# A change to a kernel

A Trainium2 kernel in raw Bass. Each change is traced through the code before it is run; then its result is given, and at the end why.

## The inputs

From the reference program:

~~~python
D_MODEL = 1024
BATCH = 1
SEQ = 128
DEPTH = 1
DEC_BATCH = 1
DEC_SEQ = 512
PAST_LEN = 128
GRID_W = 64
HG_HEADS = 4
HG_DK = 128
HG_DV = 128
HG_CHUNK = 64
DA_HEADS = 4
DA_DQK = 64
DA_DV = 2 * DA_DQK
Q_BLOCK = 128
N_EXPERTS = 16
EC_CAPACITY = 2
D_FF_EXPERT = 1024
ROPE_BASE = 10000.0
EPS = 1e-6
HG_W = HG_HEADS * HG_DK
HG_WV = HG_HEADS * HG_DV
DA_WQK = DA_HEADS * 2 * DA_DQK
DA_WV = DA_HEADS * DA_DV
SPLIT_SIZES = (HG_W, HG_W, HG_W, HG_WV, HG_WV, DA_WQK, DA_WQK, DA_WV, 2 * D_MODEL)
N_IN = sum(SPLIT_SIZES)
kernel_name = 'hybrid_hgrn2_diffattn_ec_moe_diffusion_step'
_drawn_inputs = setup_inputs
def setup_inputs(seed: int = 0) -> dict:
    key = jax.random.key(seed)
    ks = jax.random.split(key, 26)
    def nrm(k, shape, s):
        return jax.random.normal(k, shape, jnp.float32) * s
    D = D_MODEL
    return {
        'x_prompt': nrm(ks[0], (BATCH, SEQ, D), 1.0),
        'x_sample': nrm(ks[1], (DEC_BATCH, DEC_SEQ, D), 1.0),
        'cache_k': nrm(ks[2], (DEC_BATCH, DEPTH, PAST_LEN, DA_HEADS, 2, DA_DQK), 1.0),
        'cache_v': nrm(ks[3], (DEC_BATCH, DEPTH, PAST_LEN, DA_HEADS, DA_DV), 1.0),
        'state_hgrn': nrm(ks[4], (DEC_BATCH, DEPTH, 2, HG_HEADS, HG_DK, HG_DV), 0.5),
        'c': nrm(ks[5], (DEC_BATCH, D), 1.0),
        'c_ctx': nrm(ks[6], (D,), 1.0),
        'norm1_w': 1.0 + nrm(ks[7], (DEPTH, D), 0.02),
        'norm2_w': 1.0 + nrm(ks[8], (DEPTH, D), 0.02),
        'w_mod': nrm(ks[9], (DEPTH, D, 6 * D), 0.5 * D ** -0.5),
        'b_mod': nrm(ks[10], (DEPTH, 6 * D), 0.02),
        'w_in': nrm(ks[11], (DEPTH, D, N_IN), D ** -0.5),
        'b_gate': nrm(ks[12], (DEPTH, 2 * D), 0.02),
        'hgrn_lb_logits': nrm(ks[13], (2, DEPTH + 1, HG_W), 0.1),
        'hgrn_norm_w': 1.0 + nrm(ks[14], (DEPTH, HG_HEADS, HG_DV), 0.02),
        'qk_norm_w': 1.0 + nrm(ks[15], (DEPTH, 2, DA_DQK), 0.02),
        'diff_lambda': nrm(ks[16], (DEPTH, 4, DA_DQK), 0.1),
        'diff_subln_w': 1.0 + nrm(ks[17], (DEPTH, DA_DV), 0.02),
        'w_branch_hgrn': nrm(ks[18], (DEPTH, HG_WV, D), HG_WV ** -0.5),
        'w_branch_attn': nrm(ks[19], (DEPTH, DA_WV, D), DA_WV ** -0.5),
        'w_out': nrm(ks[20], (DEPTH, D, D), D ** -0.5),
        'router_w': nrm(ks[21], (DEPTH, D, N_EXPERTS), D ** -0.5),
        'w_exp_gate': nrm(ks[22], (DEPTH, N_EXPERTS, D, D_FF_EXPERT), D ** -0.5),
        'w_exp_up': nrm(ks[23], (DEPTH, N_EXPERTS, D, D_FF_EXPERT), D ** -0.5),
        'w_exp_down': nrm(ks[24], (DEPTH, N_EXPERTS, D_FF_EXPERT, D), D_FF_EXPERT ** -0.5),
    }
def setup_inputs(seed=0):
    import zlib
    import numpy as np
    out = dict(_drawn_inputs(seed))
    spreads = {}
    factors = {'cache_k': 3.467,
     'cache_v': 2.863,
     'state_hgrn': 8.0,
     'norm1_w': 3.01,
     'norm2_w': 8.0,
     'b_gate': 8.0,
     'hgrn_norm_w': 8.0,
     'qk_norm_w': 2.776,
     'diff_lambda': 7.664,
     'diff_subln_w': 25.076}
    for name, (base, spread) in spreads.items():
        noise = np.random.default_rng([zlib.crc32(name.encode()), seed]).standard_normal(out[name].shape)
        drawn = base * np.exp(spread * noise) if base else spread * noise
        out[name] = jnp.asarray(drawn.astype(out[name].dtype))
    for name, factor in factors.items():
        out[name] = (out[name] * factor).astype(out[name].dtype)
    return out
~~~

## The kernel

This version passes the check below. Parts that the changes do not touch are left out, as marked.

~~~python
from contextlib import ExitStack
import concourse.bass as bass
from concourse import mybir
F32 = mybir.dt.float32
F32R = mybir.dt.float32r
U32 = mybir.dt.uint32
U8 = mybir.dt.uint8
I32 = mybir.dt.int32
ALU = mybir.AluOpType
ACT = mybir.ActivationFunctionType
AX_X = mybir.AxisListType.X
P = 128
D = 1024
KD = D // P
NCTX, NLAT, NPAST = 128, 512, 128
T = NCTX + NLAT
NT = T // P
H = 4
DQK = 64
NE = 16
CAP_LAT, CAP_CTX = 2 * NLAT // NE, 2 * NCTX // NE
CAP = CAP_LAT + CAP_CTX
EPS = 1e-6
SCALE = DQK ** -0.5
LAM_INIT = 0.2
LEVELS = 7
C_HQ, C_FF, C_FB, C_HI, C_HG, C_DQ, C_DK, C_DV, C_GL = (512 * i for i in range(9))
TOK = [C_DQ, C_DK, C_DV, C_HI, C_HG]
# ... lines 29 to 35 stand in the diff
    gl_raw = nc.dram_tensor("gl_raw", (16, P, T), F32, kind="Internal").ap()
    w_in, w_mod = A["w_in"][0], A["w_mod"][0]
    x_tile = [A["x_prompt"][0]] + [A["x_sample"][0, i * P:(i + 1) * P, :] for i in range(4)]
    y_tile = [y_prompt[0]] + [y_sample[0, i * P:(i + 1) * P, :] for i in range(4)]
    with ExitStack() as ctx:
# ... lines 41 to 45 left out
        def take(n):
            a = arena[:, top[0]:top[0] + n]
            top[0] += n
            assert top[0] <= N_ARENA, (top[0], N_ARENA)
            return a
        NRAW = 3
        raw = [take(2048) for _ in range(NRAW)]
        o_x = top[0]
        X = take(12544)
        o_vso = top[0]
        v_hg = take(2560).rearrange("p (i n) -> p i n", i=NT)
        sg_flat = take(2560)
        sg = sg_flat.rearrange("p (h i n) -> p h i n", h=H, i=NT)
        oh = sg_flat.rearrange("p (h t) -> p h t", h=H)
        oa = take(2560).rearrange("p (h t) -> p h t", h=H)
        mg = arena[:, o_vso + 2560:o_vso + 7680].rearrange("p (c t) -> p c t", c=8)
        const = take(K_N - 14 * 64 + M8)
        o_st = top[0] - 512
        take(512)
        cols = take(K_COLS)
        ident = const[:, K_ID:K_ID + 128]
# ... lines 67 to 75 left out
        sinT = late(K_SIN, 256).rearrange("p (i e) -> p i e", i=4)
        sel = late(K_SEL, 384).rearrange("p (w n) -> p w n", w=3)
        at = [0]
        def col(n):
            at[0] += n
            return cols[:, at[0] - n:at[0]]
        n1c, n2c = col(8), col(8)
        condf = col(16).rearrange("p (k c) -> p k c", c=2)
        bcol = col(48)
        bgate = col(16)
        hnw = col(4)
# ... lines 87 to 92 stand in the diff
        oml = take(8).rearrange("p (d h) -> p d h", d=2)
        lbt = take(16).rearrange("p (d l h) -> p d l h", d=2, l=2)
        lbs = take(8).rearrange("p (d h) -> p d h", d=2)
        lam = take(4)
        modc = take(96).rearrange("p (q c) -> p q c", c=2)
        A1 = take(16).rearrange("p (k c) -> p k c", c=2)
        A2 = take(16).rearrange("p (k c) -> p k c", c=2)
        ss1, rs1 = take(5), take(5)
        ss2, rs2 = take(5), take(5)
        ones = arena[:, top[0]:top[0] + P]
        ssq, rsq = take(80).rearrange("p (n e) -> p n e", e=8), take(80).rearrange("p (n e) -> p n e", e=8)
        negh = take(8)
        mx = take(2)
        nm, zz = [take(2) for _ in range(2)], [take(2) for _ in range(2)]
        rz = [take(2) for _ in range(3)]
        mix = take(1)
        sso, rso = take(1), take(1)
        ss5, rs5 = take(5), take(5)
        rmx, rzz, rrz = take(5), take(5), take(5)
        o_mrow = top[0]
        mrow = take(512)
        gst = [take(320) for _ in range(2)]
# ... lines 115 to 207 left out
        def bank(b):
            return PS[:, 512 * b:512 * b + 512]
        xpsum = pair(3).rearrange("p (k t) -> p k t", k=KD)[:, :, 0:CAP]
# ... lines 211 to 215 left out
        free = [sem(f"psum_free{n}") for n in range(4)]
# ... lines 217 to 230 left out
        def mod_piece(j, s):
            piece(("mod", j, s), [(0, 512, 4, rows(w_mod, 512 * j, 512, 4 * s, 4))], split=False)
# ... lines 233 to 237 left out
        STEPS = []
        FIRST = (0, 2, 1, 3)
        piece(("mod", 0, 0), [(1024, 512, 2, rows(w_mod, 0, 512, 2, 2))], split=False)
        mod_piece(0, 1)
        for j in FIRST[1:]:
# ... lines 243 to 251 stand in the diff
            piece(("f", h), [(0, 128, 8, rows(w_in, C_FF + 128 * h, 128, 0, 8)), (1024, 128, 8, rows(w_in, C_FB + 128 * h, 128, 0, 8))])
            piece(("q", h), [(0, 128, 8, rows(w_in, C_HQ + 128 * h, 128, 0, 8))])
        def br_piece(b, n):
            w = A[("w_branch_hgrn", "w_branch_attn")[b]][0]
# ... lines 256 to 260 left out
        for g in range(5):
            for s in range(2):
                if (g, s) != (0, 0):
                    piece(("tok", g, s), [(0, 512, 4, rows(w_in, TOK[g], 512, 4 * s, 4))])
# ... lines 265 to 291 left out
        for n in range(10):
            g, s = n // 2, n % 2
            split(*order[n + 2])
            STEPS.append(("tok", g, s))
# ... lines 296 to 299 left out
        STEPS.append(("modc", 9))
# ... lines 301 to 306 left out
        for n in range(-1, NI + 2):
            STEPS.append(("da", n))
            if n - 1 in at_da:
                STEPS.append(("lo", at_da[n - 1]))
            if n in at_da:
                STEPS.append(("hi", at_da[n]))
# ... lines 313 to 329 left out
        for h in range(H):
            todo = projections(h + 1) if h + 1 < H else []
            for lv in range(LEVELS):
# ... lines 333 to 345 left out
                if lv == 0:
# ... lines 347 to 350 left out
                    if h == 0:
                        STEPS.append(("modc", 6))
# ... lines 353 to 373 left out
            else:
                STEPS += [("hi", ("br", 1, 0)), ("kT", h)]
            STEPS.append(("states", h))
            if h + 1 < H:
# ... lines 378 to 380 left out
                else:
                    STEPS.append(("mod", 6 + h))
            else:
                STEPS.append(("lo", ("br", 1, 0)))
                STEPS += [("ol", kt) for kt in range(4, 8)]
                STEPS.append(("hi", ("br", 0, 0)))
# ... lines 387 to 391 left out
        STEPS += [("sqr", H - 1), ("my", 0), ("sqg", H - 1), ("oT", H - 1), ("lo", ("br", 0, 0)), ("my", 1), ("oTe", H - 1)]
        STEPS += [("ol", kt) for kt in range(4)]
        LATE = [4, 5, 10, 11]
        for c in range(8):
# ... lines 396 to 402 left out
            STEPS += [("sum", *p) for p in {0: [(4, 0), (4, 1)], 2: [(4, 2)], 3: [(4, 3)], 4: [(5, 0)], 5: [(5, 1)]}.get(c, ())]
# ... lines 404 to 408 left out
        LAST = (1, 2, 3, 4, 0)
# ... lines 410 to 416 left out
            if 1 <= q <= 3:
                STEPS.append(("hT", q - 1))
        for j in LATE[2:]:
            mod_pieces(j)
# ... lines 421 to 427 stand in the diff
            return 0 if h + 1 < H else 3
        def mrow_of(j):
            return mrow2 if j in (2, 3) else mrow
        for st in STEPS:
            k = st[0]
            if k == "mod":
                j = st[1]
                use(("modrow", j), modpair(j))
            elif k == "g2":
                use(("g2", 10), 1)
            elif k == "modg":
                j = st[1]
                use(("g1", j, 0), modpair(j), 1)
                use(("g1", j, 1), modpair(j), 1, 1)
            elif k == "modc":
                if st[1] == 9:
                    use(("modcol", 9), 2, 1, 1)
                else:
                    use(("modcol", st[1]), colpair(st[1]))
            elif k == "xT":
                use(("xT", st[1]), 3 - st[1] % 2)
            elif k in ("tok", "out") and st[2] == 0:
# ... lines 450 to 502 left out
        def begin(pe, key):
            if USE[key][1]:
                pe.wait_ge(free[USE[key][0]], USE[key][1])
        def wrote(ins, key):
            return ins.then_inc(full[USE[key][0]], USE[key][3])
# ... lines 508 to 512 left out
        s_rused = sem("s_rused")
# ... lines 514 to 519 left out
        s_m0 = sem("s_m0")
        s_cond, s_mrow, s_lbe, s_lame = sem("s_cond"), sem("s_mrow"), sem("s_lbe"), sem("s_lame")
# ... lines 522 to 587 left out
        def landed(eng, key):
            eng.wait_ge(s_raw[RAWNO[key] % NRAW], rawfill[key])
        def rawv(key):
            return raw[RAWNO[key] % NRAW]
# ... lines 592 to 595 left out
        for part in ("hi", "lo"):
# ... lines 597 to 621 left out
        def _(sp):
            small = [
                (cols, A["cols"]),
                (ident, A["const"][:, K_ID:K_ID + 128]),
# ... lines 626 to 631 left out
            def load(n):
# ... lines 633 to 639 left out
                for off, cols, k, src in srcs:
                    dst = raw[n % NRAW][:, off:off + cols * k].rearrange("p (k n) -> p k n", k=k)
                    sp.dma_start(dst, src).then_inc(s_raw[n % NRAW], 16)
            def load_x(i):
                if i >= 4:
                    filled(sp, ("xT", i - 4))
                sp.dma_start(xt[i % 4], x_tile[i]).then_inc(s_x[i % 4], 16)
            def load_brow(j):
                sp.dma_start((brow11 if j == 11 else brow)[0:1, :], A["b_mod"][0:1, 512 * j:512 * j + 512]).then_inc(s_brow11 if j == 11 else s_brow, 16)
            def load_small(dst, src, sig):
                sp.dma_start(dst, src).then_inc(sig, 16)
            load_small(*small[0], s_small)
            load_small(*small[1], s_small)
            sp.dma_start(raw[0][:, 0:1024].rearrange("p (k n) -> p k n", k=2), rows(w_mod, 0, 512, 0, 2)).then_inc(s_m0, 16)
            load(0)
            load(1)
            load_x(0)
            load(2)
            load_x(1)
# ... lines 659 to 666 stand in the diff
                load_small(dst, src, s_late)
            STORES = {("gl", 3): range(0, 4), ("gl", 4): range(4, 8), ("f", 0): range(8, 12), ("q", 0): range(12, 16), ("gl", 5): range(16, 20),
                      ("mod", 6, 0): (20, 21), ("mod", 6, 1): (22, 23), ("mod", 7, 0): (24, 25, 26), ("gl", 7): (27,), ("mod", 4, 0): range(28, 32)}
            out_at = {"nk": RAWNO[("tok", 3, 1)], "nv": RAWNO[("tok", 4, 1)]}
            for n in range(9, len(PIECES) - 1):
# ... lines 672 to 676 left out
                if n == out_at["nv"]:
                    sp.wait_ge(free[USE[("tok", 2, 0)][0]], USE[("tok", 2, 0)][2])
                    sp.dma_start(new_v[0, 0].rearrange("t h d -> t (h d)"), vd[:, 0, :]).then_inc(s_nv, 16)
                if n == RAWNO[("mod", 4, 1)]:
# ... lines 681 to 687 left out
                if n == RAWNO[("mod", 5, 1)]:
# ... lines 689 to 691 left out
                for k in STORES.get(PIECES[n][0], ()):
# ... lines 693 to 708 left out
            def epiece(w, e, k, slot):
                src = w[bass.ds(e, 1), bass.ts(k, 2 * P), :].rearrange("a (k p) n -> p (a k) n", p=P)
                sp.dma_start(eraw[slot].rearrange("p (k n) -> p k n", k=2), src).then_inc(s_er[slot], 16)
# ... lines 712 to 714 left out
            for n in range(8):
                if n == NRE - NRAW:
# ... lines 717 to 719 left out
                    sp.wait_ge(*used[("mod", LATE[-1], 1)])
# ... lines 721 to 740 left out
        def _(pool):
# ... lines 742 to 775 left out
            def fetch(at_):
                g.indirect_dma_start(out=xg[0:CAP, :], out_offset=None, in_=xn_rows,
                                     in_offset=bass.IndirectOffsetOnAxis(ap=at_[0:CAP, 0:1], axis=0)).then_inc(s_gath, 16)
            def gather(e):
                pool.wait_ge(s_xgT, e)
                g.tensor_copy(icur[0:CAP, 0:1], iT[0:CAP, bass.ds(e, 1)]).then_inc(s_icp, 1)
# ... lines 782 to 784 left out
            def scatter(e):
                g.tensor_copy(iscat[0:CAP_LAT, 0:1], iS[0:CAP_LAT, bass.ds(e, 1)]).then_inc(s_icq, 1)
# ... lines 787 to 790 left out
                g.indirect_dma_start(out=y_sample[0], out_offset=bass.IndirectOffsetOnAxis(ap=iscat[0:CAP_LAT, 0:1], axis=0),
                                     in_=ye[0:CAP_LAT, :], in_offset=None, compute_op=ALU.add).then_inc(s_scat, 16)
                g.indirect_dma_start(out=y_prompt[0], out_offset=bass.IndirectOffsetOnAxis(ap=iscatc[0:CAP_CTX, 0:1], axis=0),
                                     in_=ye[CAP_LAT:CAP, :], in_offset=None, compute_op=ALU.add).then_inc(s_scat, 16)
# ... lines 795 to 801 left out
                scatter(e - 2)
            for e in range(NE - 3, NE):
                scatter(e)
        @block.scalar
        def _(act):
            a = nc.scalar
            act.wait_ge(s_small, 32)
            a.activation(cond, condf, ACT.Silu).then_inc(s_cond, 1)
            def square_x(t):
                act.wait_ge(s_x[t % 4], 16 * (t // 4 + 1))
                if t:
                    act.wait_ge(s_sq1, t)
                a.activation(sq1, xt[t % 4], ACT.Square, accum_out=ss1[:, t:t + 1]).then_inc(s_sq1, 1)
            square_x(0)
            def hi(key):
                n, w = SPLITNO[key], width(key)
                landed(act, key)
                if n >= NHL:
                    act.wait_ge(*used[SPLITS[n - NHL]])
                a.activation(hl(key)[0][:, 0:w], rawv(key)[:, 0:w], ACT.Copy).then_inc(s_hi, 1)
            def evac(dst, key, func=ACT.Copy, src=None, **kw):
                filled(act, key)
                release(a.activation(dst, src, func, **kw), key)
# ... lines 825 to 837 left out
            for n, st in enumerate(STEPS):
                k = st[0]
                if k in ("sp", "hi"):
                    hi(st[1])
# ... lines 842 to 860 stand in the diff
                        evac(G1[:, c, 512 * (j - 4):512 * (j - 3)], ("g1", j, c), src=bank(2 * modpair(j) + c))
                elif k == "hf":
                    for kt in range(4 * st[1], 4 * st[1] + 4):
                        act.wait_ge(s_hf, kt + 1)
                        a.activation(act_hi[:, kt, :], xnT[:, kt, :], ACT.Copy).then_inc(s_hh, 1)
                elif k == "tok" and st[2] == 1:
                    g = st[1]
                    for i in range(NT):
                        key = ("tok", g, i)
# ... lines 870 to 874 left out
                        elif g == 2:
                            evac(vd[:, i, :], key, src=bank(i))
                        elif g == 3:
                            evac(v_hg[:, i, :], key, src=bank(i))
                        else:
                            if i == 0:
                                act.wait_ge(s_nk, 16)
                            evac(sg[:, :, i, :], key, ACT.Silu, src=bank(i).rearrange("p (h n) -> p h n", h=H))
                elif k == "qkT":
                    act.wait_ge(s_hl, KD)
                    for i in range(NT):
                        dst = (qT, kT)[st[1]][:, :, P * i:P * i + P]
                        evac(dst, ("qkT", st[1], i), src=bank(6 + i % 2).rearrange("p (h t) -> p h t", h=H))
                elif k == "da":
# ... lines 889 to 902 left out
                    if 0 <= n < NI:
# ... lines 904 to 906 left out
                        evac(ATs[:, 0:nk], ("AT", n), src=pair(2)[:, 0:nk])
# ... lines 908 to 911 left out
                elif k == "f":
# ... lines 913 to 916 left out
                    evac(halves(Fb[:, d, :]), st, ACT.Sigmoid, src=as2(pair(1 - d)))
# ... lines 918 to 941 left out
                elif k == "prep":
# ... lines 943 to 946 left out
                    for d in range(2):
                        for c in range(NT):
                            tok, end = slice(P * c, P * c + P), P * c + (P - 1 if d == 0 else 0)
# ... lines 950 to 974 left out
                elif k == "ol":
                    kt = st[1]
# ... lines 977 to 979 left out
                    if kt < 4:
                        act.wait_ge(free[opair(kt)], USE["oT", kt][2])
                    a.activation(act_hi[:, kt, :], (oh, oa)[kt // 4][:, kt % 4, :], ACT.Copy).then_inc(s_oth, 1)
# ... lines 983 to 1022 left out
            def silu(e):
                act.wait_ge(s_eu, e * 12)
                act.wait_ge(s_aT, e)
                a.activation(aa[0:CAP, :], pair(0)[0:CAP, :], ACT.Silu).then_inc(s_silu, 1)
# ... lines 1027 to 1043 left out
            for n in range(3, 8):
                ehi_first(n)
                if n == 6:
                    act.wait_ge(s_eu, 4)
                    a.activation(aa[0:CAP, :], pair(0)[0:CAP, :], ACT.Silu).then_inc(s_silu, 1)
# ... lines 1049 to 1060 left out
        def _(dve):
# ... lines 1062 to 1073 left out
            def lo(key):
# ... lines 1075 to 1077 left out
                v.tensor_tensor(l_[:, 0:w], rawv(key)[:, 0:w], h_[:, 0:w].bitcast(F32), ALU.subtract).then_inc(s_lo, 1)
            def norm_x(t):
                dve.wait_ge(s_r1, t + 1)
                v.tensor_scalar(xt[t % 4], xt[t % 4], rs1[:, t:t + 1], None, ALU.mult).then_inc(s_xn, 1)
                own(s_xn)
# ... lines 1083 to 1093 left out
            def norm_q(g, i):
# ... lines 1095 to 1101 left out
                release(v.tensor_tensor(q3, bank(i).rearrange("p (g e) -> p g e", g=8), r, ALU.mult), ("tok", g, i))
                read(("tok", g, i))
                dve.wait_ge(free[i // 2], USE[("tok", g, i)][2])
# ... lines 1105 to 1171 left out
            def weighted(j, part):
# ... lines 1173 to 1181 left out
                for kk in (k0, k0 + 1):
                    kt = 4 * s + kk
# ... lines 1184 to 1210 left out
            def modulate_2(q):
# ... lines 1212 to 1217 left out
                release(v.tensor_tensor(h2_, pair(pr).rearrange("p (k t) -> p k t", k=KD), A2[:, :, c:c + 1].broadcast_to([P, KD, P]),
                                        ALU.mult), key)
                read(key)
                v.tensor_tensor(h2_, h2_, modc[:, 24:32, c:c + 1].broadcast_to([P, KD, P]), ALU.add).then_inc(s_h2, 1)
                own(s_h2)
            def best(r):
# ... lines 1224 to 1228 left out
                if r + 1 < CAP_LAT // 8:
# ... lines 1230 to 1235 left out
            norm_x(0)
            def prepare_lambda():
                dve.wait_ge(s_late, 80)
                m32 = mask32.rearrange("p (d l j) -> p d l j", d=2, l=LEVELS)
                for lv in range(1, LEVELS):
                    for x, r in enumerate(HALF):
                        src = m32[r, :, lv, 32 * x:32 * x + 32].rearrange("p d (g b) -> p d g b", b=64 >> lv)
                        link(v.tensor_copy(natural(masks[r, lv - 1, :], lv, True), src))
                link(v.tensor_tensor(ident64, ident[:, 0:64], ident[:, 64:128], ALU.add))
# ... lines 1245 to 1248 left out
            def modulate(kt):
                for c, tok in ((1, slice(P, T)), (0, slice(0, P))):
                    ins = v.tensor_scalar(xnT[:, kt, tok], xnT[:, kt, tok], A1[:, kt, c:c + 1], modc[:, kt, c:c + 1], ALU.mult, ALU.add)
# ... lines 1252 to 1255 left out
            def lo_x(kt):
                dve.wait_ge(s_hh, kt + 1)
                v.tensor_tensor(act_lo[:, kt, :], xnT[:, kt, :], act_hi[:, kt, :].bitcast(F32), ALU.subtract).then_inc(s_hl, 1)
                own(s_hl)
            for n, st in enumerate(STEPS):
                k = st[0]
                if k in ("sp", "lo"):
                    lo(st[1])
                elif k == "modv" or k == "modc" and st[1] not in (6, 7, 8):
                    j = st[1]
                    filled(dve, ("modcol", j))
                    src = bank(2 * colpair(j) + 1)[:, 0:8].rearrange("p (q c) -> p q c", c=2)
                    release(v.tensor_tensor(modc[:, 4 * j:4 * j + 4, :], src, bcol[:, 4 * j:4 * j + 4].unsqueeze(2).broadcast_to([P, 4, 2]),
                                            ALU.add), ("modcol", j))
                    read(("modcol", j))
                    if j in (2, 3):
                        k0 = 4 * (j - 2)
                        link(v.scalar_tensor_tensor(out=A1[:, k0:k0 + 4, :], in0=modc[:, 8 + k0:12 + k0, :], scalar=1.0,
                                                    in1=n1c[:, k0:k0 + 4].unsqueeze(2).broadcast_to([P, 4, 2]), op0=ALU.add, op1=ALU.mult))
                    if j == 8:
                        link(v.scalar_tensor_tensor(out=A2, in0=modc[:, 32:40, :], scalar=1.0,
                                                    in1=n2c.unsqueeze(2).broadcast_to([P, 8, 2]), op0=ALU.add, op1=ALU.mult))
                elif k == "sum":
                    weighted(st[1], st[2])
# ... lines 1280 to 1295 stand in the diff
                    for kt in range(k0 + 1, k0 + 4):
                        modulate(kt)
                        lo_x(kt - 1)
                    lo_x(k0 + 3)
                elif k == "tok" and st[1:] == (0, 0):
                    prepare_lambda()
                elif k == "tok" and st[2] == 1 and st[1] < 2:
# ... lines 1303 to 1373 left out
                elif k == "prep2":
# ... lines 1375 to 1377 left out
                    v.tensor_tensor(QB[:, :, P:T], qh[:, P:T].unsqueeze(1).broadcast_to([P, 2, NLAT]), E[1][:, :, P:T], ALU.mult).then_inc(s_qb, 1)
# ... lines 1379 to 1412 left out
                elif k == "ol":
                    kt = st[1]
                    dve.wait_ge(s_oth, (kt + 4) % 8 + 1)
# ... lines 1416 to 1441 left out
                elif k == "out" and st[2] == 1:
                    dve.wait_ge(s_x1in, 16 * (NT + 1))
                    dve.wait_ge(free[modpair(4)], USE[("g1", 4, 1)][2])
                    for i in range(NT):
                        residual(("out", 0, i), bank(i), i, i, 0)
                elif k == "ot" and st[2] == 1:
                    q = st[1]
                    if q == 0:
                        v.memset(work[0:CTXR.stop, :], -1.0).then_inc(s_work, 1)
                        own(s_work)
                        dve.wait_ge(free[modpair(5)], USE[("g1", 5, 1)][2])
# ... lines 1453 to 1458 left out
                elif k == "aff":
# ... lines 1460 to 1470 left out
                    v.tensor_tensor(aff[:, sl, :], aff[:, sl, :], rrz[:, sl].unsqueeze(2).broadcast_to([P, n_, NE]), ALU.mult).then_inc(s_aff, 1)
# ... lines 1472 to 1479 left out
                elif k == "top":
# ... lines 1481 to 1486 left out
                    v.tensor_copy(idxf[0:NE, 0:CAP_LAT], idxu[0:NE, 0:CAP_LAT]).then_inc(s_gi, 1)
# ... lines 1488 to 1516 left out
            def hidden(e, up_made):
                dve.wait_ge(s_silu, e + 1)
                dve.wait_ge(s_eu, up_made)
                v.tensor_tensor(aa[0:CAP, :], aa[0:CAP, :], pair(1)[0:CAP, :], ALU.mult).then_inc(s_a, 1)
# ... lines 1521 to 1523 left out
            def yout(e, pr=2, first=False):
# ... lines 1525 to 1527 left out
                v.scalar_tensor_tensor(out=ye[0:CAP, :], in0=pair(pr)[0:CAP, :], scalar=gT[0:CAP, bass.ds(e, 1)], in1=G2[0:CAP, :],
# ... lines 1529 to 1574 left out
        def _(pe):
# ... lines 1576 to 1581 left out
            def both(key, k):
                a, b = hl(key)
                return [w[:, 0:width(key)].rearrange("p (k n) -> p k n", k=k) for w in (a, b)]
            def turn_row(j):
# ... lines 1586 to 1593 stand in the diff
                for q in range(KD):
                    ins = t.transpose(pair(USE[("xT", i)][0])[:, P * q:P * q + P], xt[i % 4][:, P * q:P * q + P], ident)
                wrote(ins, ("xT", i))
            def rows_group(kind, g, s):
                key = (kind, g, s)
                pe.wait_ge(s_lo, SPLITNO[key] + 1)
                wh, wl = both(key, 4)
                for i in range(NT):
                    if s == 0:
                        begin(pe, (kind, g, i))
                    for kk in range(4):
                        kt = 4 * s + kk
                        if kind == "tok" and g == 0 and i == 0:
                            pe.wait_ge(s_hl, kt + 1)
                        if kind == "out" and g == 0 and i == 0:
                            pe.wait_ge(s_mgl, kt + 1)
                        tok = slice(P * i, P * i + P)
                        ins = mm3(bank(i), (act_hi[:, kt, tok], act_lo[:, kt, tok]), (wh[:, kk, :], wl[:, kk, :]), kt == 0, kt == 7)
# ... lines 1612 to 1617 stand in the diff
            def columns(pr, wh, wl, a0, nk, split_late=False):
                for b in range(2):
                    ins = column_half(pr, b, wh, wl, a0, nk, split_late and b == 0)
                return ins
            def column_half(pr, b, wh, wl, a0, nk, split_late=False):
                tok = slice(320 * b, 320 * b + 320)
                for kk in range(nk):
                    if split_late:
                        pe.wait_ge(s_otl, 5 + kk)
                    ins = mm3(bank(2 * pr + b)[:, 0:320], (wh[:, kk, :], wl[:, kk, :]),
                              (act_hi[:, a0 + kk, tok], act_lo[:, a0 + kk, tok]), kk == 0, kk == nk - 1)
                return ins
            def scores(n):
                h, i = ITER[n]
                for m in range(2):
                    r = slice(64 * m, 64 * m + 64)
                    begin(pe, ("s", n, m))
                    q = qT[r, h, P * i:P * i + P]
                    if i == 0:
                        ins = t.matmul(pair(m)[:, 0:P], q, kT[r, h, 0:P], start=True, stop=True)
                    else:
                        t.matmul(pair(m)[:, 0:512], q, kT[r, h, P:T], start=True, stop=True)
                        ins = t.matmul(pair(m)[:, 512:640], q, ckT[r, h, :], start=True, stop=True)
# ... lines 1641 to 1673 stand in the diff
                    branch_gate(10, bank(2), brow)
                elif k == "modg":
                    j = st[1]
                    pe.wait_ge(s_bias, j - 3)
                    for w_ in range(2):
                        begin(pe, ("g1", j, w_))
                        wrote(t.matmul(bank(2 * modpair(j) + w_), ones, wsum[j][:, w_, :], start=True, stop=True), ("g1", j, w_))
                elif k == "modc" and st[1] == 9:
                    pe.wait_ge(s_late, 80)
                    begin(pe, ("modcol", 9))
                    pe.wait_ge(*used[("mod", 9, 1)])
                    for q in range(4):
                        for c in range(2):
# ... lines 1687 to 1697 stand in the diff
                    g = st[1]
                    for i in range(NT):
                        pe.wait_ge(s_qr, 5 * g + i + 1)
                        begin(pe, ("qkT", g, i))
                        for h in range(H):
                            ins = t.transpose(bank(6 + i % 2)[:, P * h:P * h + P], yq[g][:, i, P * h:P * h + P], ident)
                        wrote(ins, ("qkT", g, i))
                elif k == "da":
# ... lines 1706 to 1724 left out
                    if 0 <= n_ < NI:
                        nt = NT if ITER[n_][1] else 1
                        pe.wait_ge(s_A, n_ + 1)
                        begin(pe, ("AT", n_))
                        for j in range(nt):
                            ins = t.transpose(pair(2)[:, P * j:P * j + P], pm[n_ % 2][0][:, P * j:P * j + P], ident)
                    if n_ >= 2:
                        pe.wait_ge(s_onb, n_ - 1)
                        ins = t.transpose(oaT, onb, ident)
                    if 0 <= n_ < NI:
                        wrote(ins, ("AT", n_))
                    elif n_ >= NI:
                        ins.then_inc(s_oaT, 1)
                elif k == "pf":
# ... lines 1739 to 1741 left out
                    if b == 0:
                        begin(pe, ("f", h, d))
                    ins = column_half(1 - d, b, wh, wl, 0, 8)
                    if b == 1:
                        wrote(ins, ("f", h, d))
                elif k == "pq":
# ... lines 1748 to 1750 left out
                    if b == 0:
                        begin(pe, ("q", h))
                    ins = column_half(1, b, wh, wl, 0, 8)
                    if b == 1:
                        wrote(ins, ("q", h))
                elif k == "diag":
                    h = st[1]
                    pe.wait_ge(s_ksum, h + 1)
                    begin(pe, st)
                    for c in range(NT):
                        for r in HALF:
                            tok = slice(P * c + r.start, P * c + r.stop)
                            ins = t.matmul(bank(2)[r, 64 * c:64 * c + 64], Fb[:, 0, tok], qh[:, tok], start=True, stop=True)
                    wrote(ins, st)
# ... lines 1765 to 1790 left out
                elif k == "o":
# ... lines 1792 to 1796 left out
                    for c in range(NT):
                        tok = slice(P * c, P * c + P)
# ... lines 1799 to 1812 left out
                elif k == "gl":
# ... lines 1814 to 1820 left out
                    tok = slice(320 * b, 320 * b + 320)
# ... lines 1822 to 1834 left out
                elif k == "ot":
# ... lines 1836 to 1841 left out
                    tok = slice(P * LAST[q], P * LAST[q] + P)
                    for kk in range(4):
                        kt = 4 * part_ + kk
# ... lines 1845 to 1890 left out
            def piece_mm(pr, ready, sl, hi_, lo_, j):
                pe.wait_ge(s_el, ready)
                wh, wl = (w[sl].rearrange("p (k n) -> p k n", k=2) for w in (EWh, EWl))
                for kk in range(2):
                    kt = 2 * j + kk
# ... lines 1896 to 1932 left out
            pe.wait_ge(free[0], USE["modrow", 11][2])
# ... lines 1934 to 1951 left out
_OUTS = [((1, 128, 1024), 'float32'), ((1, 512, 1024), 'float32'), ((1, 1, 128, 4, 2, 64), 'float32'),
         ((1, 1, 128, 4, 128), 'float32'), ((1, 1, 2, 4, 128, 128), 'float32')]
def tables():
    import numpy as np
    c = np.zeros((P, K_N), np.float32)
    c[:, K_ID:K_ID + P] = np.eye(P)
    s = np.arange(P)
    m = np.zeros((P, 2, LEVELS, 64), np.float32)
# ... lines 1960 to 1966 left out
    c[:, K_MASK:K_MASK + 14 * 64] = m.reshape(P, -1)
    c[:, K_RESET:K_RESET + T] = (np.arange(T) % P != 0)
    f = np.float32(10000.0) ** (-np.arange(16, dtype=np.float32) / np.float32(16))
    tok = np.arange(NLAT)
    ang = np.stack([(tok // 64).astype(np.float32)[:, None] * f, (tok % 64).astype(np.float32)[:, None] * f], 1)
    co, si = np.cos(ang), np.sin(ang)
    co = np.stack([co, co], 2).reshape(4, P, 64)
    si = np.stack([-si, si], 2).reshape(4, P, 64)
    c[:, K_COS:K_COS + 256] = co.transpose(1, 0, 2).reshape(P, 256)
# ... lines 1976 to 1983 stand in the diff
    def by_p(a, k):
        return np.moveaxis(a.reshape(-1, k, P), 2, 0)
# ... lines 1986 to 1992 stand in the diff
    import concourse.bacc as _bacc
    from concourse import mybir as _mybir
    from concourse.bass_utils import run_bass_kernel_spmd as _run
    nc = _bacc.Bacc("TRN2", target_bir_lowering=False, num_devices=1)
    arrays, A = {}, {}
    for name in _INS:
        a = _np.ascontiguousarray(inputs[name])
        arrays[f"in_{name}_dram"] = a
        A[name] = nc.dram_tensor(f"in_{name}_dram", a.shape, _mybir.dt.from_np(a.dtype), kind="ExternalInput").ap()
    x = {n: _np.asarray(a) for n, a in inputs.items()}
    laid = {"const": tables(), "cols": columns_of(x),
            "ckT": _np.ascontiguousarray(x["cache_k"].reshape(NPAST, H, 2 * DQK).transpose(2, 1, 0).reshape(P, H * NPAST))}
    for name, a in laid.items():
        arrays[name + "_dram"] = a
        A[name] = nc.dram_tensor(name + "_dram", a.shape, F32, kind="ExternalInput").ap()
    outs = []
    for i, (shape, dtype) in enumerate(_OUTS):
        dt = _mybir.dt.from_np(_np.dtype(dtype))
        outs.append(nc.dram_tensor(f"out_{i}_dram", shape, dt, kind="ExternalOutput").ap())
# ... lines 2012 to 2014 left out
~~~

## The check

Each version is built for the chip and then run in the instruction-level simulator with its race detector on. The run must end, and the outputs must be finite and agree with the reference within bounds. A version can fail by a data race, a semaphore race, a deadlock, NaN or inf, wrong values, a read of memory that it has not written, or a refusal by the build. The simulator fills memory that was never written with NaN and refuses most reads of bytes that still belong to an earlier tile.

## Change 1, to the kernel above

~~~diff
--- before.py
+++ after.py
@@ -29,7 +29,7 @@
 K_ID, K_MASK, K_RESET, K_SEL, K_COS, K_SIN = 0, 128, 128 + 14 * 64, 1664, 2048, 2304
 K_N = K_SIN + 256
 M8 = 14 * 64 // 4
-K_COLS = 245
+K_COLS = 247
 def fused_step(nc, A, outs):
     y_prompt, y_sample, new_k, new_v, new_state = outs
     xn_rows = nc.dram_tensor("xn_rows", (T, D), F32, kind="Internal").ap()
@@ -87,6 +87,7 @@
         subln = col(1)
         lbl = col(16).rearrange("p (d l h) -> p d l h", d=2, l=2)
         qkw = col(128).rearrange("p (m e) -> p m e", m=2)
+        pick = col(2)
         cond = take(16).rearrange("p (k c) -> p k c", c=2)
         subln8 = take(1)
         lb = take(8).rearrange("p (d h) -> p d h", d=2)
@@ -243,9 +244,8 @@
             mod_pieces(j)
             if j == 2:
                 piece(("tok", 0, 0), [(0, 512, 4, rows(w_in, TOK[0], 512, 0, 4))])
-        STEPS += [("mod", 0), ("xT", 0), ("hi", ("tok", 0, 0)), ("mod", 2), ("xT", 1), ("modc", 0), ("xT", 2), ("modc", 2),
-                  ("lo", ("tok", 0, 0)),
-                  ("mod", 1), ("xT", 3), ("xT", 4), ("hf", 0), ("mod", 3), ("modc", 1), ("modc", 3), ("hf", 1)]
+        STEPS += [("mod", 0), ("xT", 0), ("xT", 1), ("modc", 0), ("mod", 2), ("xT", 2), ("modc", 2), ("hi", ("tok", 0, 0)), ("xT", 3),
+                  ("lo", ("tok", 0, 0)), ("xT", 4), ("hf", 0), ("mod", 1), ("modc", 1), ("mod", 3), ("modc", 3), ("hf", 1)]
         def gl_piece(c):
             piece(("gl", c), [(0, 256, 8, rows(w_in, C_GL + 256 * c, 256, 0, 8))])
         def head_pieces(h):
@@ -421,7 +421,7 @@
         STEPS += [("rt", 2), ("rt", 3), ("hT", 4), ("aff", 0), ("h2e", 4), ("mod", 10), ("rt", 4), ("g2", 10), ("aff", 1), ("eh",),
                   ("mod", 11), ("top",)]
         def modpair(j):
-            return j // 2 if j < 4 else {5: 3, 6: 0, 7: 3, 8: 3, 9: 1, 10: 0, 11: 0}.get(j, 2)
+            return (0, 3, 1, 2)[j] if j < 4 else {5: 3, 6: 0, 7: 3, 8: 3, 9: 1, 10: 0, 11: 0}.get(j, 2)
         def colpair(j):
             return 2 if j == 9 else 3 if j in (6, 7, 8) else modpair(j)
         def opair(h):
@@ -659,8 +659,8 @@
             load_x(2)
             load(3)
             load_x(3)
+            load_x(4)
             load(4)
-            load_x(4)
             for n in range(5, 9):
                 load(n)
             for dst, src in small[2:]:
@@ -842,19 +842,19 @@
                 elif k == "mod":
                     j = st[1]
                     if j not in (6, 7, 8):
-                        evac(mrow_of(j)[0:2, :], ("modrow", j), src=bank(2 * modpair(j))[0:2, :])
+                        evac(mrow_of(j), ("modrow", j), src=bank(2 * modpair(j)))
                     if j == 0:
                         square_x(1)
                         square_x(2)
+                    if j == 2:
                         square_x(3)
-                    if j == 2:
                         square_x(4)
                 elif k == "g2":
                     act.wait_ge(s_mgl, 8)
                     evac(G2s[0:CAP, 0:512], ("g2", 10), src=bank(2)[0:CAP, :])
                 elif k == "modr":
                     j = st[1]
-                    evac(mrow[0:2, :], ("modrow", j), src=bank(2 * modpair(j))[0:2, :])
+                    evac(mrow, ("modrow", j), src=bank(2 * modpair(j)))
                 elif k == "modg":
                     j = st[1]
                     for c in range(2):
@@ -1280,16 +1280,11 @@
                 elif k == "xT":
                     i = st[1]
                     key = ("xT", i)
+                    if i + 1 < NT:
+                        norm_x(i + 1)
                     filled(dve, key)
                     release(v.tensor_copy(xnT[:, :, P * i:P * i + P], pair(USE[key][0]).rearrange("p (k t) -> p k t", k=KD)), key)
                     read(key)
-                    if i == 0:
-                        norm_x(1)
-                        norm_x(2)
-                    if i == 1:
-                        norm_x(3)
-                    if i == 2:
-                        norm_x(4)
                 elif k == "hf":
                     k0 = 4 * st[1]
                     modulate(k0)
@@ -1586,8 +1581,27 @@
                 begin(pe, ("modcol", j))
                 pe.wait_ge(free[modpair(j)], USE[("modrow", j)][2])
                 for q in range(4):
-                    ins = t.transpose(bank(2 * colpair(j) + 1)[:, 2 * q:2 * q + 2], mrow_of(j)[0:2, P * q:P * q + P], ident[0:2, 0:2])
+                    ins = t.matmul(bank(2 * colpair(j) + 1)[:, 2 * q:2 * q + 2], mrow_of(j)[:, P * q:P * q + P], pick, start=True, stop=True)
                 wrote(ins, ("modcol", j))
+            def product(j):
+                if j == 0:
+                    pe.wait_ge(s_cond, 1)
+                begin(pe, ("modrow", j))
+                for s in range(2):
+                    if j == 0 and s == 0:
+                        pe.wait_ge(s_m0, 16)
+                    else:
+                        landed(pe, ("mod", j, s))
+                    w = rawv(("mod", j, s)).rearrange("p (k n) -> p k n", k=4)
+                    for kk in range(4):
+                        kt = 4 * s + kk
+                        if j == 0 and kt == 2:
+                            landed(pe, ("mod", 0, 0))
+                        ins = t.matmul(bank(2 * modpair(j))[32 * kk:32 * kk + 32, :], cond[:, kt:kt + 1, :].broadcast_to([P, 16, 2]), w[:, kk, :],
+                                       start=s == 0, stop=s == 1)
+                    if s == 0:
+                        ins.then_inc(s_rused, 1)
+                wrote(ins, ("modrow", j))
             def turn_tokens(i):
                 pe.wait_ge(s_xn, i + 1)
                 begin(pe, ("xT", i))
@@ -1612,6 +1626,9 @@
                     if s == 1:
                         wrote(ins, (kind, g, i))
                     if (kind, g, s, i) == ("tok", 0, 0, 0):
+                        turn_row(1)
+                        product(3)
+                    if (kind, g, s, i) == ("tok", 0, 0, 1):
                         turn_row(3)
                 if s == 0:
                     ins.then_inc(s_wused, 1)
@@ -1641,33 +1658,14 @@
                     wrote(ins, ("s", n, m))
             def branch_gate(j, out, bias):
                 begin(pe, ("g2", j))
-                t.matmul(out, sel[0:2, 2, :], mrow[0:2, :], start=True, stop=False)
+                t.matmul(out, sel[:, 2, :], mrow, start=True, stop=False)
                 wrote(t.matmul(out, sel[0:1, 0, :], bias[0:1, :], start=False, stop=True), ("g2", j))
             pe.wait_ge(s_small, 32)
             for n, st in enumerate(STEPS):
                 k = st[0]
                 if k == "mod":
-                    j = st[1]
-                    if j == 0:
-                        pe.wait_ge(s_cond, 1)
-                    begin(pe, ("modrow", j))
-                    for s in range(2):
-                        if j == 0 and s == 0:
-                            pe.wait_ge(s_m0, 16)
-                        else:
-                            landed(pe, ("mod", j, s))
-                        w = rawv(("mod", j, s)).rearrange("p (k n) -> p k n", k=4)
-                        for kk in range(4):
-                            kt = 4 * s + kk
-                            if j == 0 and kt == 2:
-                                landed(pe, ("mod", 0, 0))
-                            ins = t.matmul(bank(2 * modpair(j))[0:2, :], cond[:, kt, :], w[:, kk, :], start=kt == 0, stop=kt == 7)
-                        if s == 0:
-                            ins.then_inc(s_rused, 1)
-                        if j == 1 and s == 0:
-                            turn_tokens(3)
-                            turn_tokens(4)
-                    wrote(ins, ("modrow", j))
+                    if st[1] != 3:
+                        product(st[1])
                 elif k == "g2":
                     pe.wait_ge(free[0], USE["modrow", 10][2])
                     pe.wait_ge(s_brow, 48)
@@ -1687,11 +1685,10 @@
                             ins = t.matmul(bank(5)[:, 2 * q + c:2 * q + c + 1], wsum[9][:, c, P * q:P * q + P], reset[:, 1:2], start=True, stop=True)
                     wrote(ins, ("modcol", 9))
                 elif k == "modc":
-                    if st[1] != 3:
+                    if st[1] not in (1, 3):
                         turn_row(st[1])
                 elif k == "xT":
-                    if st[1] < 3:
-                        turn_tokens(st[1])
+                    turn_tokens(st[1])
                 elif k in ("tok", "out"):
                     rows_group(*st)
                 elif k == "qkT":
@@ -1976,8 +1973,8 @@
     c[:, K_SIN:K_SIN + 256] = si.transpose(1, 0, 2).reshape(P, 256)
     c[0, K_SEL:K_SEL + 128] = 1
     c[1, K_SEL + 128:K_SEL + 256] = 1
-    c[1, K_SEL + 256:K_SEL + 256 + CAP_LAT] = 1
-    c[0, K_SEL + 256 + CAP_LAT:K_SEL + 256 + CAP] = 1
+    c[1::32, K_SEL + 256:K_SEL + 256 + CAP_LAT] = 1
+    c[0::32, K_SEL + 256 + CAP_LAT:K_SEL + 256 + CAP] = 1
     return c
 def columns_of(x):
     import numpy as np
@@ -1986,7 +1983,8 @@
     parts = [by_p(x["norm1_w"], 8), by_p(x["norm2_w"], 8),
              np.stack([by_p(x["c_ctx"], 8)[:, 0], by_p(x["c"], 8)[:, 0]], 2),
              by_p(x["b_mod"], 48), by_p(x["b_gate"], 16), x["hgrn_norm_w"][0].T, x["diff_subln_w"].T,
-             by_p(x["hgrn_lb_logits"], 4), np.broadcast_to(x["qk_norm_w"].reshape(1, 128), (P, 128))]
+             by_p(x["hgrn_lb_logits"], 4), np.broadcast_to(x["qk_norm_w"].reshape(1, 128), (P, 128)),
+             np.tile(np.eye(32, 2, dtype=np.float32), (4, 1))]
     return np.ascontiguousarray(np.concatenate([a.reshape(P, -1) for a in parts], 1))
 def kernel(**inputs):
     import numpy as _np
~~~

### Trace

1. The diff, in order.
 - `K_COLS` goes from 245 to 247, and `pick = col(2)` is added.
 - `STEPS` is reordered at the start.
 - `modpair` for j = 0..3 becomes 0, 3, 1, 2.
 - `load_x(4)` moves before `load(4)`.
 - ACT evacuates all of `mrow_of(j)` instead of rows 0:2, and `square_x(3)` moves to j == 2. `modr` is also full height.
 - DVE calls `norm_x(i + 1)` before each xT copy.
 - `turn_row` becomes a matmul with `pick`.
 - `product(j)` writes four 32-partition strips of a bank.
 - `turn_row(1)`, `product(3)` and `turn_row(3)` sit inside `rows_group`.
 - `branch_gate` contracts over 128 rows.
 - The `sel` table and `columns_of` gain rows or columns.

2. Is `cols` still consistent? The `col` calls give 8+8+16+48+16+4+1+16+128 = 245, plus 2 = 247. The host array appends `np.tile(np.eye(32, 2), (4, 1))`, shape [128, 2], last, where `pick` is taken. The DMA of `cols` is `small[0]`, and PE waits `s_small` 32 before its loop. The table is written before any read. The space taken in the arena grows by 8 bytes per partition; `N_ARENA` is left out, so the slack cannot be formed.

3. Does the strip arithmetic give the same row? For kk = 0..3 the output is `bank(...)[32*kk:32*kk+32, :]`. The stationary operand is `cond[:, kt:kt+1, :].broadcast_to([P, 16, 2])`, 32 columns alternating c = 0, 1. Strip kk holds the sum of kt = kk and kt = 4+kk. At s=0 `start` is true for all four and at s=1 false.
 The zero region in the Trainium skill's PSUM page is the bank times the quadrants written. Strip 1's start therefore leaves strip 0's bits alone, and the s=1 matmul adds in each quadrant. All 128 rows are written, so the full evacuation reads no unwritten row.
 Output starts 0, 32, 64 and 96 are the column tiles that the skill's TensorE page allows.

4. Does the reduction pick the right rows? `pick` has 1 at row 32q for column 0 and at row 32q+1 for column 1. The matmul with `mrow[:, P*q:P*q+P]` gives [128, 2], the four-strip sum for c = 0 and c = 1. It replaces the transpose at the same destination, 8 columns of `bank(2 * colpair(j) + 1)`. Each of the four q matmuls uses `start=True`, but none accumulates later and their columns are disjoint, so cleared bits do no harm.

5. `branch_gate`: rows 1::32 select the latent row for the first 64 columns and rows 0::32 the context row for the next 16, CAP = 80. `mrow` holds four partials per condition, all selected. The bias matmul then adds with `start=False` over columns just written. The load of `sel` is in left-out lines; `sel` itself is a full-height view of 384 columns.

6. Pair ordinals after the reorder. xT uses pair 3, 2, 3, 2, 3.
 - Pair 0: modrow 0, modcol 0, tok 0 and 1.
 - Pair 1: modrow 2, modcol 2, tok 2 and 3.
 - Pair 2: xT1, xT3, modrow 3, modcol 3, tok 4.
 - Pair 3: xT0, xT2, xT4, modrow 1, modcol 1.

 PE emits mod0, xT0, xT1, modc0, mod2, xT2, modc2, xT3, xT4, mod1, tok i=0, turn_row(1), product(3), tok i=1, turn_row(3), tok i=2..4. Each pair is visited in its `use` order. tok 4 begins on bank 4 only after modcol 3 is released, and `turn_row(3)` precedes it. tok i=0 accumulates in bank 0, which bank 4 matmuls do not touch.

7. Can the inserted PE work form a cycle? `turn_row(1)` needs ACT's evacuation of modrow 1, which follows ACT's `hf 0`. That needs DVE's `hf 0`, which follows xT4, modc0 and modc2. PE issued all of those earlier. `product(3)` needs pieces 7 and 8. Piece order is mod00, mod01, mod20, mod21, tok00, mod10, mod11, mod30, mod31 in three slots. Load 7 reuses tok00's slot, freed after its `lo`; load 8 reuses mod10's, freed by product(1). Both precede. ACT's `mod 3` evacuation precedes its `hf 1`, and PE reaches product(3) needing only `s_hl` 4. No cycle.

8. Does the x path lock? `load_x(4)` waits for xT0, which PE makes after mod0 using pieces 0 and 1, both already loaded. load(3) precedes it and needs only mod00 used. product(2) needs load(3), also before `load_x(4)`. DVE xT0 waits for `norm_x(1)`, fed by `square_x(1)` after ACT's mod 0. DVE xT2 waits for `norm_x(3)`, fed by `square_x(3)` after mod 2, and PE issues mod2 before xT2. DVE xT3 runs `norm_x(4)`; ACT's `square_x(4)` waits on `s_x[0]` 32. All progress.

9. Could ACT overwrite `mrow` early? The evacuation for j=1 waits for modrow 1, a PE matmul after `turn_row(0)`; the TensorE page states that matmuls complete in program order. The same holds for j=3 against `turn_row(2)` in `mrow2`. The definition of `mrow2`, and anything overlaying rows 2..127 of it or of `mrow`, are left out.

10. Do `hf 0` and `hf 1` have their columns? `hf 0` reads modc 0..3 (j=0) and A1 0..3 (j=2), both before it. `hf 1` reads j=1 and j=3, whose modc steps precede it. `s_rused` increments keep the order 0, 2, 1, 3.

11. No printed line yields a fault. The riskiest new access is the four-strip accumulation read at full height. It closes with `start=s == 0` per quadrant and `wrote(ins, ("modrow", j))` on the last matmul. What remains is unseen: arena slack, the `sel` load and overlays of `mrow2`. The forecast is a pass.

Verdict before the run: it passes the check (chance of passing: 80 in 100).

### Result

The version was refused by the build.

~~~text
AssertionError: matmul: the stationary operand (lhsT) lowers to [[30680, 128], [0, 16], [1, 2]], which must be a [K, M] pattern with exactly one free dimension (got 3 dims including the partition dim); slice or rearrange lhsT so its free dims merge (the compiler back end: "RHS AP can only have one free dimension")
  line 2010, in kernel: fused_step(nc, A, outs)
  line 1569, in fused_step: @block.tensor
  line 1668, in _: product(st[1])
  line 1600, in product: ins = t.matmul(bank(2 * modpair(j))[32 * kk:32 * kk + 32, :], cond[:, kt:kt + 1, :].broadcast_to([P, 16, 2]), w[:, kk, :],
~~~

## Trying a fix

The message refuses the stationary operand of `product`: `cond[:, kt:kt + 1, :].broadcast_to([P, 16, 2])` lowers to [[30680, 128], [0, 16], [1, 2]]. A step of 0 over 16 and a step of 1 over 2 cannot merge, yet lhsT takes one free dimension. The change set it off by widening `cond[:, kt, :]` to 32 columns. A repair needs 32 written, finite columns at one step, the pair for `kt` first. Only rows 32q and 32q + 1 count: `pick` and `sel` hold zeros against the others. In `cols`, `condf` occupies columns 16 to 31 and `bcol` 32 to 79, so with Silu applied in place the window from column 16 + 2 * kt ends by column 61. A table of 256 replicated columns would also serve, but arena slack is not printed. No other printed stationary operand has this broadcast.

~~~diff
--- before.py
+++ after.py
@@ -89,5 +89,6 @@
         qkw = col(128).rearrange("p (m e) -> p m e", m=2)
         pick = col(2)
-        cond = take(16).rearrange("p (k c) -> p k c", c=2)
+        cond = condf
+        cond_win = cols[:, 16:62]
         subln8 = take(1)
         lb = take(8).rearrange("p (d h) -> p d h", d=2)
@@ -1598,5 +1599,5 @@
                         if j == 0 and kt == 2:
                             landed(pe, ("mod", 0, 0))
-                        ins = t.matmul(bank(2 * modpair(j))[32 * kk:32 * kk + 32, :], cond[:, kt:kt + 1, :].broadcast_to([P, 16, 2]), w[:, kk, :],
+                        ins = t.matmul(bank(2 * modpair(j))[32 * kk:32 * kk + 32, :], cond_win[:, 2 * kt:2 * kt + 32], w[:, kk, :],
                                        start=s == 0, stop=s == 1)
                     if s == 0:
~~~

The slice lowers to one free dimension of step 1 and count 32. `s_small` and `s_cond` cover all its columns, and the unused output rows are finite and meet zeros. The space taken in the arena shrinks by 16 columns. The risks are a left-out write over `cols` while later products run, a left-out use of the raw `condf`, and faults the refusal hid: the load of `sel`, the height of `mrow2`, or the new order. These lower the odds moderately. Chance of passing: 72 in 100.

The patched version passed the check.

The run confirms that the one-step window builds and that the outputs agree with the reference with in-place Silu, the neighbouring `bcol` values in unused rows and the reordered steps; the patched version was not run on a chip. The patch cures the fault and adds no order. It gives up the raw `condf` values and makes each product depend on finite columns beside them. The load of `sel`, the definition of `mrow2` and any later write over `cols` stand in left-out lines, so that they serve the patched version rests on the run and not on printed code.

## Why change 1 failed

The rule comes from the builder's message: a matmul's stationary operand is a [K, M] pattern with exactly one free dimension. A single step cannot walk 0, 1, 0, 1, so the repeated pair has no such form. The removed line passed `cond[:, kt, :]`, whose only free dimension is the pair itself, and that protected the passing kernel. The build stops at the first product traced, j = 0, since `("mod", 0)` opens `STEPS`.

On a chip. The build refuses this version, so no program exists and nothing reaches a chip.

The trace in hindsight. Step 3 went wrong. It called the broadcast operand "32 columns alternating c = 0, 1". The values are described correctly, but their number was taken as enough for a legal stationary operand, and the lowered pattern was never written out. The view `"p (k c) -> p k c"` with c = 2 and the broadcast to `[P, 16, 2]` were both printed, so the two free dimensions were visible before the run.

Step 11 repeated the miss with "No printed line yields a fault" and named the strip accumulation as the riskiest access, after step 3 had tested only its output side and its sums. The strip sums of step 3 and the `pick` arithmetic of step 4 recount correctly. The patched version keeps the order that steps 6 to 9 trace, and it ran and passed.

To carry over. When a change feeds a matmul's stationary operand through `broadcast_to` or a rearranged view, write out its [step, count] pairs and check that the free dimensions merge into one, as the builder's message demands.
